# A change to a kernel

A Trainium2 kernel in Tile. Each change is traced through the code before it is run; then its result is given, and at the end why.

## The inputs

From the reference program:

~~~python
D_MODEL = 2048
BATCH = 1
SEQ = 256
DEPTH = 1
N_HEADS = 16
HEAD_DIM = 128
D_LIN = N_HEADS * HEAD_DIM
CONV_QKV = 4
CHUNK = 64
POOL_WINDOWS = (2, 4, 8, 16)
N_POOL_GROUPS = len(POOL_WINDOWS)
D_POOL = D_MODEL
POOL_GROUP_DIM = D_POOL // N_POOL_GROUPS
D_FF = 5632
CONV_FFN = 3
EPS = 1e-6
D_IN_PROJ = 4 * D_LIN + 2 * N_HEADS + D_POOL + 2 * D_MODEL
kernel_name = "hybrid_gdn_pool_convglu_trunk"
_drawn_inputs = setup_inputs
def setup_inputs(seed: int = 0) -> dict:
    key = jax.random.key(seed)
    ks = jax.random.split(key, 20)
    f32 = jnp.float32
    def nrm(k, shape, scale):
        return jax.random.normal(k, shape, f32) * scale
    def gain(k, shape):
        return 1.0 + 0.02 * jax.random.normal(k, shape, f32)
    x = jax.random.normal(ks[0], (BATCH, SEQ, D_MODEL), f32)
    a_init = jax.random.uniform(ks[4], (DEPTH, N_HEADS), f32, 1.0, 16.0)
    dt = jnp.exp(jax.random.uniform(ks[5], (DEPTH, N_HEADS), f32, np.log(1e-3), np.log(1e-1)))
    dt_bias = dt + jnp.log(-jnp.expm1(-dt))
    return {
        "x": x,
        "norm_mix_w": gain(ks[1], (DEPTH, D_MODEL)),
        "w_in": nrm(ks[2], (DEPTH, D_MODEL, D_IN_PROJ), D_MODEL ** -0.5),
        "conv_qkv_w": nrm(ks[3], (DEPTH, CONV_QKV, 3 * D_LIN), CONV_QKV ** -0.5),
        "a_log": jnp.log(a_init),
        "dt_bias": dt_bias,
        "gdn_norm_w": gain(ks[6], (DEPTH, HEAD_DIM)),
        "pool_w": nrm(ks[7], (DEPTH, N_POOL_GROUPS, POOL_GROUP_DIM, POOL_GROUP_DIM), POOL_GROUP_DIM ** -0.5),
        "pool_scale": gain(ks[8], (DEPTH, D_POOL)),
        "w_out": nrm(ks[9], (DEPTH, D_MODEL, D_MODEL), D_MODEL ** -0.5),
        "norm_ffn_w": gain(ks[10], (DEPTH, D_MODEL)),
        "w_up": nrm(ks[11], (DEPTH, D_MODEL, 2 * D_FF), D_MODEL ** -0.5),
        "conv_ffn_w": nrm(ks[12], (DEPTH, CONV_FFN, D_FF), CONV_FFN ** -0.5),
        "conv_ffn_b": nrm(ks[13], (DEPTH, D_FF), 0.02),
        "w_down": nrm(ks[14], (DEPTH, D_FF, D_MODEL), D_FF ** -0.5),
        "norm_final_w": gain(ks[15], (D_MODEL,)),
    }
def setup_inputs(seed=0):
    import zlib
    import numpy as np
    out = dict(_drawn_inputs(seed))
    spreads = {}
    factors = {'norm_mix_w': 3.73,
     'gdn_norm_w': 26.761,
     'pool_scale': 22.147,
     'norm_ffn_w': 15.191,
     'conv_ffn_b': 21.378,
     'norm_final_w': 7.545}
    for name, (base, spread) in spreads.items():
        noise = np.random.default_rng([zlib.crc32(name.encode()), seed]).standard_normal(out[name].shape)
        drawn = base * np.exp(spread * noise) if base else spread * noise
        out[name] = __import__('jax').numpy.asarray(drawn.astype(out[name].dtype))
    for name, factor in factors.items():
        out[name] = (out[name] * factor).astype(out[name].dtype)
    return out
~~~

## The kernel

This version passes the check below. Parts that the changes do not touch are left out, as marked.

~~~python
from contextlib import ExitStack
import concourse.bass as bass
import concourse.tile as tile
from concourse import bass_utils, mybir
from concourse._compat import with_exitstack
F32 = mybir.dt.float32
F32R = mybir.dt.float32r
I32 = mybir.dt.int32
AF = mybir.ActivationFunctionType
ALU = mybir.AluOpType
P = 128
S = 256
D = 2048
NH = 16
KD = D // P
DFF = 5632
KF = DFF // P
EPS = 1e-6
WINDOWS = (2, 4, 8, 16)
PAD = 16
C_Q, C_K, C_V, C_Z = 0, 2048, 4096, 6144
C_B, C_P, C_GA, C_GB = 8192, 8224, 10272, 12320
B0 = 32
NR = P // B0
AHEAD = 2
WAIT = 5
LATE = (26, 24, 22, 18)
@with_exitstack
def kernel_body(
# ... lines 30 to 32 left out
    norm_mix_w: bass.AP,
    w_in: bass.AP,
    conv_qkv_w: bass.AP,
    a_log: bass.AP,
    dt_bias: bass.AP,
    gdn_norm_w: bass.AP,
    pool_w: bass.AP,
    pool_scale: bass.AP,
    w_out: bass.AP,
# ... lines 42 to 48 left out
):
    nc = tc.nc
    mm = nc.tensor.matmul
    cpool = ctx.enter_context(tc.tile_pool(name="cpool", bufs=1))
    big = ctx.enter_context(tc.tile_pool(name="big", bufs=1))
    wpool = ctx.enter_context(tc.tile_pool(name="wpool", bufs=3))
    dpool = ctx.enter_context(tc.tile_pool(name="dram", bufs=2, space=bass.MemoryType.DRAM))
    psm = ctx.enter_context(tc.tile_pool(name="psm", bufs=2, space=bass.MemoryType.PSUM))
    psg = ctx.enter_context(tc.tile_pool(name="psg", bufs=4, space=bass.MemoryType.PSUM))
    cnt = [0]
    def nm(s):
        cnt[0] += 1
        return f"{s}_{cnt[0]}"
    def pg(shape=(P, 512)):
        return psg.tile(list(shape), F32, tag="g", name=nm("psg"))
    def cols(w, base, nk):
        return [w[c * 256 : (c + 1) * 256, base : base + 512].rearrange("(k p) f -> p k f", p=P)
                for c in range(nk // 2)]
    srcs = []
    for g in range(4):
        for base in (C_K, C_Q, C_V, C_P, C_GB):
            srcs += cols(w_in[0], base + 512 * g, KD)
            if g == 0 and base == C_K:
                srcs += [w_in[0, c * 1024 : (c + 1) * 1024, C_B : C_B + P].rearrange("(k p) f -> p k f", p=P)
                         for c in range(2)]
        srcs += cols(pool_w[0, g], 0, 4)
        for base in (C_Z, C_GA):
            srcs += cols(w_in[0], base + 512 * g, KD)
    outw = [cols(w_out[0], 512 * c, KD) for c in range(4)]
    srcs += outw[0][:6] + outw[1][:6] + outw[0][6:] + outw[1][6:] + outw[2] + outw[3]
    for c in range(DFF // 512):
        srcs += cols(w_up[0], 512 * c, KD) + cols(w_up[0], DFF + 512 * c, KD)
    down = [cols(w_down[0], 512 * c, KF) for c in range(4)]
    LAST = KF // 2 - 1
    KEEP = (9, 12, 15, 18)
    kept = {}
    for kp in range(LAST):
        srcs += [down[c][kp] for c in range(4)]
        if kp in KEEP:
            kept[len(srcs)] = KEEP.index(kp)
            srcs.append(down[KEEP.index(kp)][LAST])
    made = []
    taken = [0]
# ... lines 92 to 94 left out
    HALVES = 2
    def weights(ahead=AHEAD):
        begin(taken[0] + ahead + 1)
        taken[0] += 1
        return made[taken[0] - 1]
    def load(n):
        while len(loads) < min(len(srcs), n):
            src = srcs[len(loads)]
            raw = wpool.tile(list(src.shape), F32, tag="raw", name=nm("raw"), bufs=4)
            for k in range(2) if len(loads) < HALVES else (slice(None),):
                last_load[0] = nc.sync.dma_start(raw[:, k], src[:, k]).ins
            loads.append(raw)
    def begin_half(n, k):
        if k == 0:
            made.append(tuple(wpool.tile([P, 2, 512], F32R, tag=tag, name=nm(tag)) for tag in ("whi", "wlo")))
        hi, lo = made[n]
        nc.scalar.copy(hi[:, k], loads[n][:, k])
        nc.vector.tensor_tensor(lo[:, k], loads[n][:, k], hi[:, k].bitcast(F32), op=ALU.subtract)
    def begin(n):
        while len(made) < min(len(srcs), n):
# ... lines 115 to 118 left out
            hi = wpool.tile(shape, F32R, tag="whi", name=nm("whi")) if keep is None else \
# ... lines 120 to 125 left out
            else:
                lo = wpool.tile(shape, F32R, tag="wlo", name=nm("wlo")) if keep is None else \
# ... lines 128 to 130 left out
    side_work = [iter(())]
    def side():
        next(side_work[0], None)
    def drain():
        for _ in side_work[0]:
            pass
    def pm():
        return psm.tile([P, 2, 512], F32, tag="m", name=nm("psm"))
    later = []
    def gemm_a(lh, ll, nk, steps=None, ps=None):
        ps = pm() if ps is None else ps
        for c in range(nk // 2) if steps is None else steps:
            if c == 1:
                while later:
                    later.pop(0)()
            hi, lo = weights()
            for kk in range(2):
                k = 2 * c + kk
                for t in range(2):
                    mm(ps[:, t, :], lh(k, t), hi[:, kk, :], start=(k == 0), stop=False)
                    mm(ps[:, t, :], ll(k, t), hi[:, kk, :], start=False, stop=False)
                    mm(ps[:, t, :], lh(k, t), lo[:, kk, :], start=False, stop=(k == nk - 1))
                side()
        return ps
# ... lines 155 to 172 left out
    def merged(ps, dst):
        for f in range(4):
            low_half = fp.tile([P, S], F32, tag="lh", bufs=3, name=nm("lh"))
            nc.scalar.copy(low_half, ps[f][:, 1, :])
            nc.vector.tensor_tensor(dst[:, f, :], ps[f][:, 0, :], low_half, op=ALU.add)
        return dst
    def turned(src):
        out = []
        for f2 in range(2):
            pt = pg([P, 2, S])
            for ff in range(2):
                f = 2 * f2 + ff
                for t in range(2):
                    nc.tensor.transpose(pt[:, ff, t * P : (t + 1) * P], src[:, t, f * P : (f + 1) * P], ident)
            out.append(pt)
        return out
    ones = cpool.tile([P, P], F32, name="ones")
    nc.gpsimd.memset(ones, 1.0)
    ident = cpool.tile([P, P], F32, name="ident")
    nc.gpsimd.affine_select(ident, ones, pattern=[[-1, P]], compare_op=ALU.is_equal, fill=0.0, base=0,
                            channel_multiplier=1)
    epsx = cpool.tile([P, 2], F32, name="epsx")
    nc.gpsimd.memset(epsx, -0.5)
    pr0 = pm()
    def runup(n):
        for _ in range(n):
            mm(pr0[:, 0, :P], ones, ones, start=True, stop=True)
    runup(9)
    def mtile(i, shape, dt, name):
        return big.tile(shape, dt, tag=f"m{i}", name=name)
    mix = tc.tile_pool(name="mix", bufs=1)
    mp = mix.__enter__()
    nmrows = mp.tile([KD, P], F32, tag="w1", name="nmrows")
    rows = nc.scalar.dma_start(nmrows, norm_mix_w[0].rearrange("(r p) -> r p", p=P))
    first = cpool.tile([P, 1], F32, name="first")
# ... lines 208 to 219 left out
    nmw = cpool.tile([P, KD], F32, name="nmw")
    xhl = big.tile([P, KD, 2, S], F32R, tag="xhl", name="xhl")
    xhi, xlo = xhl[:, :, 0, :], xhl[:, :, 1, :]
    def turn_x(c, ks=range(4)):
        pts = []
        for k in (4 * c + k for k in ks):
            pt = pg([P, S])
            for t in range(2):
                nc.tensor.transpose(pt[:, t * P : (t + 1) * P], x0[c][:, t, (k % 4) * P : (k % 4 + 1) * P], ident)
            pts.append((k, pt))
        return pts
    def parts_x(pts):
        for k, pt in pts:
            hi = nc.scalar.activation(xhi[:, k, :], pt, AF.Copy, scale=nmw[:, k : k + 1])
            lo = nc.vector.scalar_tensor_tensor(xlo[:, k, :], pt, nmw[:, k : k + 1], xhi[:, k, :].bitcast(F32),
                                                op0=ALU.mult, op1=ALU.subtract)
        return hi.ins, lo.ins
    ssq4 = cpool.tile([P, 2, 4], F32, tag="ssq4", name="ssq4a")
    def square_x(c):
        for t in range(2):
            junk = cpool.tile([P, 512], F32, tag="sqj", name=nm("junk"))
            nc.scalar.activation(junk, x0[c][:, t, :], AF.Square, accum_out=ssq4[:, t, c : c + 1])
    def xh(k, t):
        return xhi[:, k, t * P : (t + 1) * P]
    def xl(k, t):
        return xlo[:, k, t * P : (t + 1) * P]
    ps_k0 = pm()
    def products_k0(c, kks, hi, lo):
        for w, part in ((hi, xh), (hi, xl), (lo, xh)):
            for kk in kks:
                k = 2 * c + kk
                for t in range(2):
                    mm(ps_k0[:, t, :], part(k, t), w[:, kk, :], start=(k == 0 and w is hi and part is xh),
                       stop=(k == KD - 1 and w is lo))
    def tile_k0(c):
        products_k0(c, range(2), *weights(-1))
# ... lines 256 to 287 left out
    NV = 16 + KF
    V_FFN, V_CB = 0, 16
    vrows = mp.tile([NV, P], F32, tag="th", name="vrows")
    cqrows = mp.tile([96, 2, P], F32, tag="cy", bufs=2, name="cqrows")
    cfrows = mp.tile([66, 2, P], F32, tag="cy", bufs=2, name="cfrows")
    alb = cpool.tile([P, NH], F32, name="alb")
    dtb = cpool.tile([P, NH], F32, name="dtb")
    gwb = mp.tile([P, P], F32, name="gwb")
# ... lines 296 to 300 left out
        for off, n, src in ((V_FFN, 16, norm_ffn_w), (V_CB, KF, conv_ffn_b)):
# ... lines 302 to 305 left out
    vec = cpool.tile([P, NV], F32, name="vec")
# ... lines 307 to 309 left out
    cqw = cpool.tile([P, 192], F32, name="cqw")
# ... lines 311 to 314 left out
    cfw = cpool.tile([P, 132], F32, name="cfw")
# ... lines 316 to 319 left out
    def scales(g):
        psb = mp.tile([P, 512], F32, tag="psb", name=nm("psb"))
        with tc.issue_after(last_act):
            nc.scalar.dma_start(psb, pool_scale[0, 512 * g : 512 * g + 512].partition_broadcast(P))
        return psb
    last_pow = [None]
    def rstd_rows(ssq, dst):
        ms = cpool.tile([P, 2], F32, name=nm("ms"))
        nc.vector.tensor_scalar(ms, ssq, 1.0 / D, EPS, op0=ALU.mult, op1=ALU.add)
        rs = cpool.tile([P, 2], F32, name=nm("rs"))
# ... lines 330 to 332 left out
        pr = pg()
        for t in range(2):
            dg = cpool.tile([P, P], F32, tag="diag", bufs=2, name=nm("diag"))
# ... lines 336 to 339 left out
    ssq = cpool.tile([P, 2], F32, name="ssq")
    nc.vector.tensor_reduce(ssq, ssq4, axis=mybir.AxisListType.X, op=ALU.add)
    rs1 = rstd_rows(ssq, None)
    rsh = cpool.tile([P, 2], F32, name="rsh")
    nc.vector.tensor_scalar(rsh, rs1, 0.5, None, op0=ALU.mult)
    rsq = cpool.tile([P, 2], F32, name="rsq")
    nc.vector.tensor_scalar(rsq, rs1, 0.25, None, op0=ALU.mult)
    tri = mp.tile([P, P], F32, name="tri")
    nc.gpsimd.affine_select(tri, ones, pattern=[[1, P]], compare_op=ALU.is_ge, fill=0.0, base=0,
                            channel_multiplier=-1)
    low = mp.tile([P, P], F32, name="low")
    nc.gpsimd.affine_select(low, ones, pattern=[[-1, P]], compare_op=ALU.is_gt, fill=0.0, base=0,
                            channel_multiplier=1)
    lowr = mp.tile([P, P], F32R, name="lowr")
    nc.vector.tensor_copy(lowr, low)
    idb = mp.tile([P, 8, B0], F32, name="idb")
    for cq in range(4):
        pr = slice(32 * cq, 32 * cq + 32)
# ... lines 358 to 360 left out
    tio = mp.tile([P, PAD], F32, name="tio")
    nc.gpsimd.iota(tio, pattern=[[1, PAD]], base=1, channel_multiplier=0, allow_small_or_imprecise_dtypes=True)
    icnt = mp.tile([P, 4, PAD], F32, name="icnt")
# ... lines 364 to 366 left out
    id2 = mp.tile([64, 32], F32, name="id2")
    nc.vector.tensor_tensor(id2, ident[:64, 0:32], ident[:64, 32:64], op=ALU.add)
    sel = mp.tile([P, 4, 32], F32, name="sel")
# ... lines 370 to 374 left out
        hi, lo = weights()
        for kk in range(8):
            k = 8 * c + kk
            mm(pba, hi[:, kk, :], xhl[:, k], start=(k == 0), stop=(k == KD - 1))
    bat = mp.tile([64, 2, S], F32, tag="w2", name="bat")
# ... lines 380 to 384 left out
    bas = mp.tile([P, 2, 32], F32, name="bas")
    for t in range(2):
        nc.vector.tensor_scalar(bas[:, t, :], pbt[:, t, :], rs1[:, t : t + 1], None, op0=ALU.mult)
    beta = mp.tile([P, 2, NH], F32, name="beta")
    nc.scalar.activation(beta, bas[:, :, 0:NH], AF.Tanh, scale=0.5)
    nc.vector.tensor_scalar(beta, beta, 0.5, 0.5, op0=ALU.mult, op1=ALU.add)
    av = mp.tile([P, 2, NH], F32, name="av")
    nc.vector.tensor_tensor(av, bas[:, :, NH : 2 * NH], dtb.unsqueeze(1).to_broadcast([P, 2, NH]), op=ALU.add)
    na = mp.tile([P, 2, NH], F32, name="na")
    nc.vector.tensor_scalar(na, av, -1.0, None, op0=ALU.mult)
    nc.vector.tensor_tensor(na, na, av, op=ALU.min)
    uu = mp.tile([P, 2, NH], F32, name="uu")
    nc.scalar.activation(uu, na, AF.Exp)
    s1 = mp.tile([P, 2, NH], F32, name="s1")
# ... lines 399 to 401 left out
    s2 = mp.tile([P, 2, NH], F32, name="s2")
    nc.vector.tensor_tensor(s2, s1, s1, op=ALU.mult)
    lp = mp.tile([P, 2, NH], F32, name="lp")
# ... lines 405 to 411 left out
    ea = mp.tile([P, NH], F32, name="ea")
    nc.scalar.activation(ea, alb, AF.Exp)
    nc.vector.tensor_scalar(ea, ea, -1.0, None, op0=ALU.mult)
    glog = mp.tile([P, 2, NH], F32, name="glog")
    nc.vector.tensor_tensor(glog, lp, ea.unsqueeze(1).to_broadcast([P, 2, NH]), op=ALU.mult)
    ghi = mp.tile([P, 2, NH], F32R, name="ghi")
    nc.vector.tensor_copy(ghi, glog)
    glo = mp.tile([P, 2, NH], F32, name="glo")
# ... lines 420 to 422 left out
    tail = mp.tile([P, NH], F32, name="tail")
# ... lines 424 to 426 left out
    head = mp.tile([P, NH], F32, name="head")
    nc.scalar.activation(head, psh, AF.Exp)
    nhead = mp.tile([P, NH], F32, name="nhead")
    nc.vector.tensor_scalar(nhead, head, -1.0, None, op0=ALU.mult)
    Ta = mp.tile([P, 8, P], F32, name="T")
    TTa = mp.tile([P, 8, P], F32, name="TT")
    def fixed_parts():
        nc.gpsimd.memset(Ta, 0.0)
        nc.gpsimd.memset(TTa, 0.0)
    half = mp.tile([P, 2, 1], F32, name="half")
    nc.gpsimd.memset(half, 0.5)
    mhi = []
    mlo = []
    SH = 3
    vrow = dpool.tile([4, SH + S, 512], F32, tag="vrow", bufs=1, name="vrow")
    zr = mp.tile([P, 2, 512], F32, tag="mv", name="zr")
# ... lines 443 to 446 left out
    def evict(ps, by=None):
        by = rs1 if by is None else by
        e = mp.tile([P, 2, 512], F32, tag="ev", bufs=1, name=nm("ev"))
        for t in range(2):
            nc.scalar.activation(e[:, t, :], ps[:, t, :], AF.Copy, scale=by[:, t : t + 1])
        return e
    def v_taps(g):
        taps = []
        for n, tag in enumerate(("sz", "yb")):
            tp = mp.tile([P, 2, 512], F32, tag=tag, name=nm("taps"))
            for i in range(2):
                with tc.issue_after(last_load[0]):
                    nc.sync.dma_start(tp[:, i, :], conv_qkv_w[0, 2 * n + i, C_V + 512 * g : C_V + 512 * g + 512]
                                      .partition_broadcast(P))
                taps.append(tp[:, i, :].unsqueeze(1).to_broadcast([P, 2, 512]))
        taps_of[g] = taps
    taps_of = {}
    moved_of = {}
    def v_moved(e, g, vt):
        nc.vector.tensor_tensor(vt, e, taps_of[g][3], op=ALU.mult)
        moved_of[g] = []
        for j in (1, 2, 3):
            m = mp.tile([P, 2, 512], F32, name=nm("mv"), **(dict(tag="cy", bufs=2) if j < 3 else dict(tag="mv")))
            nc.sync.dma_start(m, vrow[g, SH - j : SH - j + S, :].rearrange("(t p) d -> p t d", p=P))
            moved_of[g].append(m)
    def v_conv(g, vt):
        vt = vt.rearrange("p t h d -> p t (h d)")
        for j, m in zip((2, 1, 0), moved_of[g]):
            nc.vector.tensor_tensor(m, m, taps_of[g][j], op=ALU.mult)
            nc.vector.tensor_tensor(vt, vt, m, op=ALU.add)
            yield
        th = mp.tile([P, 2, 512], F32, tag="th", name=nm("th"))
        nc.scalar.activation(th, vt, AF.Tanh)
        yield
        nc.vector.scalar_tensor_tensor(vt, th, 1.0, vt, op0=ALU.add, op1=ALU.mult)
        yield
    def conv_silu(e, kind, g, dst):
        pts = turned(e)
        y = mp.tile([P, 4, S], F32, tag="cy", bufs=2, name=nm("cy"))
        for f in range(4):
            r = kind * 16 + 4 * g + f
            gs = pts[f // 2][:, f % 2, :]
            def w(j):
                return cqw[:, j * 48 + r : j * 48 + r + 1]
            nc.scalar.activation(y[:, f, :], gs, AF.Copy, scale=w(3))
            for j in (2, 1, 0):
                s = 3 - j
                nc.vector.scalar_tensor_tensor(y[:, f, s:], gs[:, : S - s], w(j), y[:, f, s:],
                                               op0=ALU.mult, op1=ALU.add)
        th = mp.tile([P, 4, S], F32, tag="th", name=nm("th"))
        nc.scalar.activation(th, y, AF.Tanh)
        k_conv.append(nc.vector.scalar_tensor_tensor(dst, th, 1.0, y, op0=ALU.add, op1=ALU.mult).ins)
    k_conv = []
    ending = []
    def gdn(g, kq, vt, conv, res):
        ga0 = mp.tile([P, 4, 512], F32, tag="ga0", name=nm("ga0"))
        ga1 = mp.tile([P, 4, 256], F32, tag="ga1", name=nm("ga1"))
        ssk = mp.tile([P, 2, 4], F32, tag="ssk", name=nm("ssk"))
        nk = mp.tile([P, 2, 4], F32, tag="nk", name=nm("nk"))
        sj = mp.tile([P, 2, 4], F32, tag="sj", name=nm("sj"))
        dec0 = mp.tile([P, 4, P], F32, tag="dec0", name=nm("dec0"))
        dec1 = mp.tile([P, 4, P], F32, tag="dec1", name=nm("dec1"))
        for hp in range(2):
            h0 = 2 * hp
            rx = []
            for part, gp in (("h", ghi.bitcast(F32)), ("l", glo)):
                r0 = mp.tile([P, 2, P], F32R, tag="r0" + part, name=nm("r0"))
                r1 = mp.tile([P, 2, P], F32R, tag="r1" + part, name=nm("r1"))
# ... lines 515 to 531 left out
        for hp in range(2):
# ... lines 533 to 535 left out
            for h in (h0, h0 + 1):
# ... lines 537 to 540 left out
                jk = mp.tile([P, P], F32, tag="jk", name=nm("jk"))
# ... lines 542 to 566 left out
        def lt(h, t):
            return ga0[:, h, 0:P] if t == 0 else ga1[:, h, 0:P]
        cdd = dpool.tile([8, P, B0], F32, tag="cdd", name=nm("cdd"))
        for r in range(NR):
            rs = slice(B0 * r, B0 * (r + 1))
            for t, gt in ((0, ga0), (1, ga1)):
                nc.sync.dma_start(cdd[4 * t : 4 * t + 4, rs, :].rearrange("q p i -> p q i"), gt[rs, :, rs])
        lb = mp.tile([P, B0, B0], F32, tag="dec0", name=nm("lb"))
        for cq in range(4):
            nc.sync.dma_start(lb[32 * cq : 32 * cq + 32], cdd.rearrange("q (r j) i -> (q r) j i", j=B0))
        yield
        q2 = kq[:, :, 1, :]
        nc.scalar.activation(q2, q2, AF.Square)
        yield
        qx = kq[:, :, 0, :]
        nc.vector.transpose(qx, q2)
        yield
        qp = mp.tile([P, 32], F32, tag="qp", name=nm("qp"))
        nc.vector.tensor_reduce(qp.rearrange("p (h c) -> p h c", h=4), qx.rearrange("p h (c j) -> p h c j", j=32), axis=mybir.AxisListType.X,
                                op=ALU.add)
        yield
        pn = pg([P, 4, 2, 4])
        mm(pn.rearrange("p h t c -> p (h t c)"), sel.rearrange("p b i -> p (b i)"), qp, start=True, stop=True)
        ro = mp.tile([P, 2, 4], F32, tag="ro", name=nm("ro"))
        for c in range(4):
            pr = slice(32 * c, 32 * c + 32)
            nc.vector.tensor_scalar(ro[pr], pn[pr, :, :, c].rearrange("p h t -> p t h"), EPS * P, EPS * EPS * P,
                                    op0=ALU.mult, op1=ALU.add)
        for _ in range(WAIT - 3 + LATE[g]):
            yield
        tb = mp.tile([P, 8, B0], F32, tag="tb", name=nm("tb"))
        tmp = mp.tile([P, 8, B0], F32, tag="tmp", name=nm("tmp"))
        with tc.issue_after(last_split[0]):
            nc.vector.tensor_copy(tb, idb)
        for j in range(B0 - 1):
            tv = tmp[:, :, j + 1 :]
            nc.vector.tensor_tensor(tv, lb[:, j, j + 1 :].unsqueeze(1).to_broadcast([P, 8, B0 - 1 - j]),
                                    tb[:, :, j : j + 1].to_broadcast([P, 8, B0 - 1 - j]), op=ALU.mult)
            nc.vector.tensor_tensor(tb[:, :, j + 1 :], tb[:, :, j + 1 :], tv, op=ALU.subtract)
            if j % 3 == 2:
                yield
        tbd = dpool.tile([32, 4, 8 * B0], F32, tag="tbd", name=nm("tbd"))
        for cq in range(4):
            nc.sync.dma_start(tbd[:, cq], tb[32 * cq : 32 * cq + 32].rearrange("p c i -> p (c i)"))
        for r in range(NR):
            rs = slice(B0 * r, B0 * (r + 1))
            nc.sync.dma_start(TTa[rs, :, rs], tbd.rearrange("(q r) a (c i) -> r (a c) q i", q=8, i=B0)[r])
        for _ in conv:
            yield
        for h in range(4):
            for t in range(2):
                nc.scalar.activation(vt[:, t, h, :], vt[:, t, h, :], AF.Copy, scale=nk[:, t, h : h + 1])
        for _ in range(WAIT - 3):
            yield
        for r in range(NR):
            rs = slice(B0 * r, B0 * (r + 1))
            nc.vector.transpose(Ta[rs, :, rs], TTa[rs, :, rs])
        yield
        while g == 3 and not ending:
            yield
        if g == 3:
            yield
        def step(n):
            for _ in range(n if g == 3 else 1):
                yield
        probs = [(t, i) for t in range(2) for i in range(2)]
        T = [Ta.rearrange("p (t h) c -> p t h c", t=2)[:, :, 2 * hp : 2 * hp + 2] for hp in range(2)]
        TT = [TTa.rearrange("p (t h) c -> p t h c", t=2)[:, :, 2 * hp : 2 * hp + 2] for hp in range(2)]
        pairs = [(slice(o, o + 32), slice(o + 32, o + 64)) for o in (0, 64)]
        U = []
        for hp in range(2):
            pu = pg([P, 2, 2, 32])
            for t, i in probs:
                for lo, up in pairs:
                    mm(pu[up, t, i, :], lt(2 * hp + i, t)[lo, up], T[hp][lo, t, i, lo], start=True, stop=True)
            u = mp.tile([P, 2, 2, 32], F32, tag="U", bufs=2, name=nm("U"))
            for lo, up in pairs:
                nc.scalar.copy(u[up], pu[up])
            U.append(u)
        yield from step(3)
        for hp in range(2):
            px = pg([P, 2, 2, 32])
            for t, i in probs:
                for lo, up in pairs:
# ... lines 651 to 655 left out
        lo, up = slice(0, 64), slice(64, 128)
        U = []
        for hp in range(2):
# ... lines 659 to 661 left out
            u = mp.tile([P, 2, 2, 64], F32, tag="U", bufs=2, name=nm("U"))
# ... lines 663 to 671 left out
        w1 = mp.tile([P, 4, P], F32, tag="w1", name=nm("w1"))
        w2 = mp.tile([P, 4, P], F32, tag="w2", name=nm("w2"))
# ... lines 674 to 678 left out
        pr = pg([P, 4, P])
# ... lines 680 to 696 left out
        for h in range(4):
            mm(po[0][:, h, :], ga0[:, h, 256:384], w1[:, h, :], start=True, stop=True)
        for h in range(4):
            mm(po[1][:, h, :], ga1[:, h, P : 2 * P], w2[:, h, :], start=True, stop=True)
        nc.vector.tensor_tensor(vt[:, 1], vt[:, 0], po[1], op=ALU.add)
        po = [po[0], vt[:, 1]]
        yield from step(2)
        so = mp.tile([P, 2, 4], F32, tag="so", name=nm("so"))
        for t in range(2):
            o2 = mp.tile([P, 4, P], F32, tag="dec1", name=nm("o2"))
            nc.scalar.activation(o2, po[t], AF.Square, scale=float(P) ** -0.5)
            nc.vector.tensor_reduce(so[:, t, :], o2, axis=mybir.AxisListType.X, op=ALU.add)
        yield
        nc.vector.tensor_tensor(ro, ro, so, op=ALU.add)
        nc.gpsimd.tensor_tensor(ro, ro, epsx[:, 0:1].unsqueeze(2).to_broadcast([P, 2, 4]), op=ALU.pow)
        for t in range(2):
            nc.vector.tensor_scalar(ro[:, t, :], ro[:, t, :], rsq[:, t : t + 1], None, op0=ALU.mult)
        yield
        res.append((po, ro))
    for g in range(4):
        kq = mp.tile([P, 4, 2, S], F32, tag="kq", bufs=1, name=nm("kq"))
        for kind, dst in ((1, kq[:, :, 0, :]), (0, kq[:, :, 1, :])):
            ps = ps_k0 if kind == 1 and g == 0 else gemm_a(xh, xl, KD)
            e = evict(ps)
            later.append(lambda e=e, kind=kind, g=g, dst=dst: conv_silu(e, kind, g, dst))
        vt = mp.tile([P, 2, 4, P], F32, tag="vt", name=nm("vt"))
        vt2 = vt.rearrange("p t h d -> p t (h d)")
        res = []
        later.append(lambda g=g, kq=kq, vt=vt, res=res: side_work.__setitem__(0, gdn(g, kq, vt, v_conv(g, vt), res)))
        v_taps(g)
        if g == 0:
            def after_k(k_conv=k_conv[0]):
                with tc.issue_after(last_pow[0]), tc.issue_after(k_conv):
                    fixed_parts()
            later.append(after_k)
        e = evict(gemm_a(xh, xl, KD), rsh)
        nc.sync.dma_start(vrow[g, SH : SH + S, :].rearrange("(t p) d -> p t d", p=P), e)
        later.append(lambda e=e, g=g, vt2=vt2: v_moved(e, g, vt2))
        win = WINDOWS[g]
        psb = scales(g)
        ps = gemm_a(xh, xl, KD)
        e = evict(ps, rsh)
        phi = mtile(g, [P, 4, S], F32R, nm("phi"))
        plo = []
        def pooled(e=e, g=g, win=win, phi=phi, plo=plo):
            u = mp.tile([P, 4, S], F32, tag="pu", name=nm("pu"))
            for f2, pt in enumerate(turned(e)):
                nc.scalar.copy(u[:, 2 * f2 : 2 * f2 + 2, :], pt)
            src, n = u, 1
            while n < win:
                if n * 4 == win or n * 16 == win:
                    dst = mp.tile([P, 4, S], F32, tag="pa", name=nm("pa"))
                else:
                    dst = mtile(4 + g, [P, 4, S], F32, nm("pb"))
                nc.scalar.copy(dst[:, :, 0:n], src[:, :, 0:n])
                nc.vector.tensor_tensor(dst[:, :, n:], src[:, :, n:], src[:, :, : S - n], op=ALU.add)
                src, n = dst, 2 * n
            pool = mp.tile([P, 4, S], F32, tag="pa", name=nm("pool"))
            nc.vector.tensor_tensor(pool[:, :, 0:win], src[:, :, 0:win],
                                    icnt[:, g, 0:win].unsqueeze(1).to_broadcast([P, 4, win]), op=ALU.mult)
            nc.vector.tensor_tensor(pool[:, :, 0:win], pool[:, :, 0:win], u[:, :, 0:win], op=ALU.subtract)
            nc.vector.scalar_tensor_tensor(pool[:, :, win:], src[:, :, win:], 1.0 / win, u[:, :, win:],
                                           op0=ALU.mult, op1=ALU.subtract)
            nc.scalar.copy(phi, pool)
            plo.append(mtile(4 + g, [P, 4, S], F32R, nm("plo")))
            nc.vector.tensor_tensor(plo[0], pool, phi.bitcast(F32), op=ALU.subtract)
        later.append(pooled)
        def gate(ps, tag):
            th = mp.tile([P, 2, 512], F32, tag=tag, name=nm("gate"))
            for t in range(2):
                nc.scalar.activation(th[:, t, :], ps[:, t, :], AF.Tanh, scale=rsh[:, t : t + 1])
            return th
        tb = gate(gemm_a(xh, xl, KD), "th")
        ps = gemm_a(lambda k, t: phi[:, k, t * P : (t + 1) * P], lambda k, t: plo[0][:, k, t * P : (t + 1) * P], 4)
        yb = mp.tile([P, 2, 512], F32, tag="yb", name=nm("yb"))
        nc.vector.tensor_tensor(yb, ps, psb.unsqueeze(1).to_broadcast([P, 2, 512]), op=ALU.mult)
        nc.vector.scalar_tensor_tensor(yb, tb, 1.0, yb, op0=ALU.add, op1=ALU.mult)
        ps = gemm_a(xh, xl, KD)
        sz = mp.tile([P, 2, 512], F32, tag="sz", name=nm("sz"))
        nc.vector.scalar_tensor_tensor(sz, gate(ps, "th"), 1.0, ps, op0=ALU.add, op1=ALU.mult)
        if g == 3:
            fixed_order = ExitStack()
            fixed_order.enter_context(tc.manual_schedule(engines={mybir.EngineType.PE}))
            ps = gemm_a(xh, xl, KD, range(6))
            ending.append(True)
            ps = gemm_a(xh, xl, KD, range(6, 8), ps)
        else:
            ps = gemm_a(xh, xl, KD)
        ta = gate(ps, "th")
        nc.vector.scalar_tensor_tensor(sz, ta, 1.0, sz, op0=ALU.add, op1=ALU.mult)
        sz4 = sz.rearrange("p t (h d) -> p (t h) d", h=4)
        nc.vector.tensor_tensor(sz4, sz4, gwb.unsqueeze(1).to_broadcast([P, 8, P]), op=ALU.mult)
        def gated(sz=sz, res=res, yb=yb):
            po, ro = res[0]
            for t in range(2):
                nc.vector.tensor_tensor(sz[:, t, :], po[t].rearrange("p h d -> p (h d)"), sz[:, t, :], op=ALU.mult)
            for t in range(2):
                for h in range(4):
                    hs = slice(h * P, (h + 1) * P)
                    nc.vector.scalar_tensor_tensor(sz[:, t, hs], sz[:, t, hs], ro[:, t, h : h + 1], yb[:, t, hs],
                                                   op0=ALU.mult, op1=ALU.add)
        if g < 3:
            drain()
            gated()
        mh = mtile(g, [P, 4, S], F32R, f"mhi{g}")
        ml = mtile(4 + g, [P, 4, S], F32R, f"mlo{g}")
        mhi.append(mh)
        mlo.append(ml)
        def mixed(sz=sz, mh=mh, ml=ml):
            for f2, pt in enumerate(turned(sz)):
                fs = slice(2 * f2, 2 * f2 + 2)
                nc.scalar.copy(mh[:, fs, :], pt)
                nc.vector.tensor_tensor(ml[:, fs, :], pt, mh[:, fs, :].bitcast(F32), op=ALU.subtract)
        if g < 3:
            later.append(mixed)
    def at(tiles):
        return lambda k, t: tiles[k // 4][:, k % 4, t * P : (t + 1) * P]
    def end(steps):
        yield from steps
        gated()
        for _ in range(4):
            yield
        mixed()
    side_work[0] = end(side_work[0])
    early = [gemm_a(at(mhi), at(mlo), KD, range(n)) for n in (6, 6)]
    drain()
    fixed_order.close()
    mix.__exit__(None, None, None)
    fp = ctx.enter_context(tc.tile_pool(name="ffn", bufs=1))
    xt = fp.tile([P, 2, D], F32, name="xt")
    for c in range(4):
        cs = slice(c * 512, (c + 1) * 512)
        nc.scalar.dma_start(xt[:, :, cs], x[0, :, cs].rearrange("(t p) d -> p t d", p=P))
    fhl = big.tile([P, KD, 2, S], F32R, tag="xhl", name="fhl")
    fhi, flo = fhl[:, :, 0, :], fhl[:, :, 1, :]
    ssq4 = cpool.tile([P, 2, 4], F32, tag="ssq4", name="ssq4b")
    for c in range(4):
# ... lines 834 to 837 left out
        xs = xt[:, :, c * 512 : (c + 1) * 512]
        nc.vector.tensor_tensor(xs, xs, ps, op=ALU.add)
        for t in range(2):
            jk = cpool.tile([P, 512], F32, tag="sqj", name=nm("sqj"))
# ... lines 842 to 854 left out
    ssq2 = cpool.tile([P, 2], F32, name="ssq2")
    nc.vector.tensor_reduce(ssq2, ssq4, axis=mybir.AxisListType.X, op=ALU.add)
    rb2 = cpool.tile([P, S], F32, tag="rb", name="rb2")
    rs2 = rstd_rows(ssq2, rb2)
# ... lines 859 to 861 left out
    for c in range(DFF // 512):
        ps = gemm_b(lambda k: fhl[:, k], KD)
        gs = fp.tile([P, 4, S], F32, tag="gs", bufs=2, name=nm("gs"))
        nc.vector.tensor_tensor(gs, merged(ps, gs), rb2b, op=ALU.mult)
        y = fp.tile([P, 4, S], F32, tag="y", name=nm("y"))
# ... lines 867 to 874 left out
        nc.scalar.activation(y, y, AF.Gelu)
        ps = gemm_b(lambda k: fhl[:, k], KD)
        nc.vector.tensor_tensor(gs, merged(ps, gs), y, op=ALU.mult)
        if c < 4:
            hh = mtile(c, [P, 4, S], F32R, f"hhi{c}")
            hl = mtile(4 + c, [P, 4, S], F32R, f"hlo{c}")
        else:
            hh = fp.tile([P, 4, S], F32R, name=f"hhi{c}")
            hl = fp.tile([P, 4, S], F32R, name=f"hlo{c}")
        nc.scalar.copy(hh, gs)
        nc.vector.tensor_tensor(hl, gs, hh.bitcast(F32), op=ALU.subtract)
        hhi.append(hh)
        hlo.append(hl)
    nfin = big.tile([P, D], F32, tag="xhl", name="nfin")
    nc.scalar.dma_start(nfin, norm_final_w.partition_broadcast(P))
    acc = [[pg() for t in range(2)] for c in range(2)]
    for c in range(2):
        ps = pm()
        acc.append([ps[:, t, :] for t in range(2)])
    lh, ll = at(hhi), at(hlo)
    def down_part(kp, c, t, hi, lo):
        for kk in range(2):
            k = 2 * kp + kk
            mm(acc[c][t], lh(k, t), hi[:, kk, :], start=(k == 0), stop=False)
            mm(acc[c][t], ll(k, t), hi[:, kk, :], start=False, stop=False)
            mm(acc[c][t], lh(k, t), lo[:, kk, :], start=False, stop=(k == KF - 1))
    wk = []
    for kp in range(LAST - 1):
        for c in range(4):
            w = weights()
            for t in range(2):
                down_part(kp, c, t, *w)
        if kp in KEEP:
            wk.append(weights())
    ws = []
    for c in range(4):
        ws.append(weights())
        if c == 0:
            for t in range(2):
                down_part(LAST - 1, c, t, *ws[c])
    ssq5 = cpool.tile([P, 2, 4], F32, name="ssq5")
    part = cpool.tile([P, 2], F32, name="part")
    rs = cpool.tile([P, 2], F32, name="rsf")
    for t in range(2):
        ts = slice(t, t + 1)
        def scaled(c, by, queue):
            xs = xt[:, t, c * 512 : (c + 1) * 512]
            if by is nc.scalar:
                nc.scalar.activation(xs, xs, AF.Copy, scale=rs[:, ts])
            elif c < 3:
                nc.vector.tensor_scalar(xs, xs, rs[:, ts], None, op0=ALU.mult)
            else:
                nc.vector.scalar_tensor_tensor(xs, xs, rs[:, ts], nfin[:, c * 512 : (c + 1) * 512],
                                               op0=ALU.mult, op1=ALU.mult)
            queue.dma_start(out[0, t * P : (t + 1) * P, c * 512 : (c + 1) * 512], xs)
        for c in range(4):
            if c:
                down_part(LAST - 1, c, t, *ws[c])
            down_part(LAST, c, t, *wk[c])
            xs = xt[:, t, c * 512 : (c + 1) * 512]
            nc.vector.scalar_tensor_tensor(xs, acc[c][t], rs2[:, ts], xs, op0=ALU.mult, op1=ALU.add)
            jk = cpool.tile([P, 512], F32, tag="sqj", name=nm("sqj"))
            nc.scalar.activation(jk, xs, AF.Square, accum_out=ssq5[:, t, c : c + 1])
            if c < 3:
                nc.vector.tensor_tensor(xs, xs, nfin[:, c * 512 : (c + 1) * 512], op=ALU.mult)
            if c == 2:
                nc.vector.tensor_reduce(part[:, ts], ssq5[:, t, 0:3], axis=mybir.AxisListType.X, op=ALU.add)
                nc.vector.tensor_scalar(part[:, ts], part[:, ts], 1.0 / D, EPS, op0=ALU.mult, op1=ALU.add)
        nc.vector.tensor_scalar(rs[:, ts], ssq5[:, t, 3:4], 1.0 / D, part[:, ts], op0=ALU.mult, op1=ALU.add)
        nc.gpsimd.tensor_tensor(rs[:, ts], rs[:, ts], epsx[:, 0:1], op=ALU.pow)
        scaled(2, nc.vector, nc.sync)
        scaled(0, nc.scalar, nc.sync)
        scaled(3, nc.vector, nc.sync)
        scaled(1, nc.scalar, nc.scalar)
_INS = ["x", "norm_mix_w", "w_in", "conv_qkv_w", "a_log", "dt_bias", "gdn_norm_w", "pool_w", "pool_scale",
        "w_out", "norm_ffn_w", "w_up", "conv_ffn_w", "conv_ffn_b", "w_down", "norm_final_w"]
_OUTS = [((1, 256, 2048), "float32")]
def kernel(**inputs):
    import numpy as _np
    import concourse.bacc as _bacc
    import concourse.tile as _tile
    from concourse import mybir as _mybir
    from concourse.bass_utils import run_bass_kernel_spmd as _run
    nc = _bacc.Bacc("TRN2", target_bir_lowering=False, num_devices=1)
    arrays, args = {}, []
    for name in _INS:
        a = _np.ascontiguousarray(inputs[name])
        if a.dtype.kind in "iu":
            a = a.astype(_np.int64)
        arrays[f"in_{name}_dram"] = a
        args.append(nc.dram_tensor(f"in_{name}_dram", a.shape, _mybir.dt.from_np(a.dtype), kind="ExternalInput").ap())
    for i, (shape, dtype) in enumerate(_OUTS):
        dt = _mybir.dt.from_np(_np.dtype(dtype))
        args.append(nc.dram_tensor(f"out_{i}_dram", shape, dt, kind="ExternalOutput").ap())
# ... lines 969 to 974 left out
~~~

## The check

Each version is built for the chip and then run in the instruction-level simulator with its race detector on. The run must end, and the outputs must be finite and agree with the reference within bounds. A version can fail by a data race, a semaphore race, a deadlock, NaN or inf, wrong values, a read of memory that it has not written, or a refusal by the build. The simulator fills memory that was never written with NaN and refuses most reads of bytes that still belong to an earlier tile. Tile gives a tile its slot at its first write; tiles of one tag take their slots in the order in which the code first writes them, while other ready work may be reordered; a deadlock over slots is found when the kernel is built. The race detector takes semaphore waits and drains, with what follows from them, as order. Queue order serves between TensorE's matmuls and transposes, except in the row-tile case below; on another engine it does not order a compute instruction's write after an earlier compute instruction's read, whatever the distance. It also counts as data races, when nothing orders them, two engines on one PSUM bank and 32-partition quadrant, reads included; two matmuls from different row tiles of one tiling mode into one bank and quadrant; and two Pool instructions in which different Q7 cores both read or both write the same 16 partitions, the cores being counted from each operand's start partition. A wait on an engine's compute instruction covers its earlier compute instructions. Most reads of SBUF or PSUM bytes last written under another tensor's name are refused, padding included.

## Change 1, to the kernel above

~~~diff
--- before.py
+++ after.py
@@ -17,6 +17,7 @@
 KF = DFF // P
 EPS = 1e-6
 WINDOWS = (2, 4, 8, 16)
+ORDER = (1, 2, 3, 0)
 PAD = 16
 C_Q, C_K, C_V, C_Z = 0, 2048, 4096, 6144
 C_B, C_P, C_GA, C_GB = 8192, 8224, 10272, 12320
@@ -65,16 +66,16 @@
         return [w[c * 256 : (c + 1) * 256, base : base + 512].rearrange("(k p) f -> p k f", p=P)
                 for c in range(nk // 2)]
     srcs = []
-    for g in range(4):
+    for n, g in enumerate(ORDER):
         for base in (C_K, C_Q, C_V, C_P, C_GB):
             srcs += cols(w_in[0], base + 512 * g, KD)
-            if g == 0 and base == C_K:
+            if n == 0 and base == C_K:
                 srcs += [w_in[0, c * 1024 : (c + 1) * 1024, C_B : C_B + P].rearrange("(k p) f -> p k f", p=P)
                          for c in range(2)]
-        srcs += cols(pool_w[0, g], 0, 4)
-        for base in (C_Z, C_GA):
-            srcs += cols(w_in[0], base + 512 * g, KD)
-    outw = [cols(w_out[0], 512 * c, KD) for c in range(4)]
+        ends = [cols(w_in[0], C_Z + 512 * g, KD), cols(pool_w[0, g], 0, 4), cols(w_in[0], C_GA + 512 * g, KD)]
+        for n2 in (0, 2, 1) if n == 3 else (0, 1, 2):
+            srcs += ends[n2]
+    outw = [[cols(w_out[0], 512 * c, KD)[2 * g + h] for g in ORDER for h in range(2)] for c in range(4)]
     srcs += outw[0][:6] + outw[1][:6] + outw[0][6:] + outw[1][6:] + outw[2] + outw[3]
     for c in range(DFF // 512):
         srcs += cols(w_up[0], 512 * c, KD) + cols(w_up[0], DFF + 512 * c, KD)
@@ -498,7 +499,7 @@
         k_conv.append(nc.vector.scalar_tensor_tensor(dst, th, 1.0, y, op0=ALU.add, op1=ALU.mult).ins)
     k_conv = []
     ending = []
-    def gdn(g, kq, vt, conv, res):
+    def gdn(n, g, kq, vt, conv, res):
         ga0 = mp.tile([P, 4, 512], F32, tag="ga0", name=nm("ga0"))
         ga1 = mp.tile([P, 4, 256], F32, tag="ga1", name=nm("ga1"))
         ssk = mp.tile([P, 2, 4], F32, tag="ssk", name=nm("ssk"))
@@ -585,14 +586,7 @@
         nc.vector.tensor_reduce(qp.rearrange("p (h c) -> p h c", h=4), qx.rearrange("p h (c j) -> p h c j", j=32), axis=mybir.AxisListType.X,
                                 op=ALU.add)
         yield
-        pn = pg([P, 4, 2, 4])
-        mm(pn.rearrange("p h t c -> p (h t c)"), sel.rearrange("p b i -> p (b i)"), qp, start=True, stop=True)
-        ro = mp.tile([P, 2, 4], F32, tag="ro", name=nm("ro"))
-        for c in range(4):
-            pr = slice(32 * c, 32 * c + 32)
-            nc.vector.tensor_scalar(ro[pr], pn[pr, :, :, c].rearrange("p h t -> p t h"), EPS * P, EPS * EPS * P,
-                                    op0=ALU.mult, op1=ALU.add)
-        for _ in range(WAIT - 3 + LATE[g]):
+        for _ in range(WAIT - 3 + LATE[n]):
             yield
         tb = mp.tile([P, 8, B0], F32, tag="tb", name=nm("tb"))
         tmp = mp.tile([P, 8, B0], F32, tag="tmp", name=nm("tmp"))
@@ -611,6 +605,14 @@
         for r in range(NR):
             rs = slice(B0 * r, B0 * (r + 1))
             nc.sync.dma_start(TTa[rs, :, rs], tbd.rearrange("(q r) a (c i) -> r (a c) q i", q=8, i=B0)[r])
+        pn = pg([P, 4, 2, 4])
+        mm(pn.rearrange("p h t c -> p (h t c)"), sel.rearrange("p b i -> p (b i)"), qp, start=True, stop=True)
+        ro = mp.tile([P, 2, 4], F32, tag="ro", name=nm("ro"))
+        for c in range(4):
+            pr = slice(32 * c, 32 * c + 32)
+            nc.vector.tensor_scalar(ro[pr], pn[pr, :, :, c].rearrange("p h t -> p t h"), EPS * P, EPS * EPS * P,
+                                    op0=ALU.mult, op1=ALU.add)
+        yield
         for _ in conv:
             yield
         for h in range(4):
@@ -622,12 +624,12 @@
             rs = slice(B0 * r, B0 * (r + 1))
             nc.vector.transpose(Ta[rs, :, rs], TTa[rs, :, rs])
         yield
-        while g == 3 and not ending:
+        while n == 3 and not ending:
             yield
-        if g == 3:
+        if n == 3:
             yield
-        def step(n):
-            for _ in range(n if g == 3 else 1):
+        def step(steps):
+            for _ in range(steps if n == 3 else 1):
                 yield
         probs = [(t, i) for t in range(2) for i in range(2)]
         T = [Ta.rearrange("p (t h) c -> p t h c", t=2)[:, :, 2 * hp : 2 * hp + 2] for hp in range(2)]
@@ -713,18 +715,18 @@
             nc.vector.tensor_scalar(ro[:, t, :], ro[:, t, :], rsq[:, t : t + 1], None, op0=ALU.mult)
         yield
         res.append((po, ro))
-    for g in range(4):
+    for n, g in enumerate(ORDER):
         kq = mp.tile([P, 4, 2, S], F32, tag="kq", bufs=1, name=nm("kq"))
         for kind, dst in ((1, kq[:, :, 0, :]), (0, kq[:, :, 1, :])):
-            ps = ps_k0 if kind == 1 and g == 0 else gemm_a(xh, xl, KD)
+            ps = ps_k0 if kind == 1 and n == 0 else gemm_a(xh, xl, KD)
             e = evict(ps)
             later.append(lambda e=e, kind=kind, g=g, dst=dst: conv_silu(e, kind, g, dst))
         vt = mp.tile([P, 2, 4, P], F32, tag="vt", name=nm("vt"))
         vt2 = vt.rearrange("p t h d -> p t (h d)")
         res = []
-        later.append(lambda g=g, kq=kq, vt=vt, res=res: side_work.__setitem__(0, gdn(g, kq, vt, v_conv(g, vt), res)))
+        later.append(lambda n=n, g=g, kq=kq, vt=vt, res=res: side_work.__setitem__(0, gdn(n, g, kq, vt, v_conv(g, vt), res)))
         v_taps(g)
-        if g == 0:
+        if n == 0:
             def after_k(k_conv=k_conv[0]):
                 with tc.issue_after(last_pow[0]), tc.issue_after(k_conv):
                     fixed_parts()
@@ -736,21 +738,21 @@
         psb = scales(g)
         ps = gemm_a(xh, xl, KD)
         e = evict(ps, rsh)
-        phi = mtile(g, [P, 4, S], F32R, nm("phi"))
+        phi = mtile(n, [P, 4, S], F32R, nm("phi"))
         plo = []
-        def pooled(e=e, g=g, win=win, phi=phi, plo=plo):
+        def pooled(e=e, n=n, g=g, win=win, phi=phi, plo=plo):
             u = mp.tile([P, 4, S], F32, tag="pu", name=nm("pu"))
             for f2, pt in enumerate(turned(e)):
                 nc.scalar.copy(u[:, 2 * f2 : 2 * f2 + 2, :], pt)
-            src, n = u, 1
-            while n < win:
-                if n * 4 == win or n * 16 == win:
+            src, reach = u, 1
+            while reach < win:
+                if reach * 4 == win or reach * 16 == win:
                     dst = mp.tile([P, 4, S], F32, tag="pa", name=nm("pa"))
                 else:
-                    dst = mtile(4 + g, [P, 4, S], F32, nm("pb"))
-                nc.scalar.copy(dst[:, :, 0:n], src[:, :, 0:n])
-                nc.vector.tensor_tensor(dst[:, :, n:], src[:, :, n:], src[:, :, : S - n], op=ALU.add)
-                src, n = dst, 2 * n
+                    dst = mtile(4 + n, [P, 4, S], F32, nm("pb"))
+                nc.scalar.copy(dst[:, :, 0:reach], src[:, :, 0:reach])
+                nc.vector.tensor_tensor(dst[:, :, reach:], src[:, :, reach:], src[:, :, : S - reach], op=ALU.add)
+                src, reach = dst, 2 * reach
             pool = mp.tile([P, 4, S], F32, tag="pa", name=nm("pool"))
             nc.vector.tensor_tensor(pool[:, :, 0:win], src[:, :, 0:win],
                                     icnt[:, g, 0:win].unsqueeze(1).to_broadcast([P, 4, win]), op=ALU.mult)
@@ -758,30 +760,35 @@
             nc.vector.scalar_tensor_tensor(pool[:, :, win:], src[:, :, win:], 1.0 / win, u[:, :, win:],
                                            op0=ALU.mult, op1=ALU.subtract)
             nc.scalar.copy(phi, pool)
-            plo.append(mtile(4 + g, [P, 4, S], F32R, nm("plo")))
+            plo.append(mtile(4 + n, [P, 4, S], F32R, nm("plo")))
             nc.vector.tensor_tensor(plo[0], pool, phi.bitcast(F32), op=ALU.subtract)
-        later.append(pooled)
+        if n < 3:
+            later.append(pooled)
         def gate(ps, tag):
             th = mp.tile([P, 2, 512], F32, tag=tag, name=nm("gate"))
             for t in range(2):
                 nc.scalar.activation(th[:, t, :], ps[:, t, :], AF.Tanh, scale=rsh[:, t : t + 1])
             return th
         tb = gate(gemm_a(xh, xl, KD), "th")
-        ps = gemm_a(lambda k, t: phi[:, k, t * P : (t + 1) * P], lambda k, t: plo[0][:, k, t * P : (t + 1) * P], 4)
         yb = mp.tile([P, 2, 512], F32, tag="yb", name=nm("yb"))
-        nc.vector.tensor_tensor(yb, ps, psb.unsqueeze(1).to_broadcast([P, 2, 512]), op=ALU.mult)
-        nc.vector.scalar_tensor_tensor(yb, tb, 1.0, yb, op0=ALU.add, op1=ALU.mult)
+        nc.vector.scalar_tensor_tensor(yb, tb, 1.0, psb.unsqueeze(1).to_broadcast([P, 2, 512]),
+                                       op0=ALU.add, op1=ALU.mult)
         ps = gemm_a(xh, xl, KD)
         sz = mp.tile([P, 2, 512], F32, tag="sz", name=nm("sz"))
         nc.vector.scalar_tensor_tensor(sz, gate(ps, "th"), 1.0, ps, op0=ALU.add, op1=ALU.mult)
-        if g == 3:
+        def pool_product():
+            ps = gemm_a(lambda k, t: phi[:, k, t * P : (t + 1) * P],
+                        lambda k, t: plo[0][:, k, t * P : (t + 1) * P], 4)
+            nc.vector.tensor_tensor(yb, yb, ps, op=ALU.mult)
+        if n < 3:
+            pool_product()
+            ps = gemm_a(xh, xl, KD)
+        else:
             fixed_order = ExitStack()
             fixed_order.enter_context(tc.manual_schedule(engines={mybir.EngineType.PE}))
-            ps = gemm_a(xh, xl, KD, range(6))
-            ending.append(True)
-            ps = gemm_a(xh, xl, KD, range(6, 8), ps)
-        else:
-            ps = gemm_a(xh, xl, KD)
+            ps = gemm_a(xh, xl, KD, range(3))
+            pooled()
+            ps = gemm_a(xh, xl, KD, range(3, 8), ps)
         ta = gate(ps, "th")
         nc.vector.scalar_tensor_tensor(sz, ta, 1.0, sz, op0=ALU.add, op1=ALU.mult)
         sz4 = sz.rearrange("p t (h d) -> p (t h) d", h=4)
@@ -795,11 +802,14 @@
                     hs = slice(h * P, (h + 1) * P)
                     nc.vector.scalar_tensor_tensor(sz[:, t, hs], sz[:, t, hs], ro[:, t, h : h + 1], yb[:, t, hs],
                                                    op0=ALU.mult, op1=ALU.add)
-        if g < 3:
+        if n < 3:
             drain()
             gated()
-        mh = mtile(g, [P, 4, S], F32R, f"mhi{g}")
-        ml = mtile(4 + g, [P, 4, S], F32R, f"mlo{g}")
+        else:
+            ending.append(True)
+            pool_product()
+        mh = mtile(n, [P, 4, S], F32R, f"mhi{n}")
+        ml = mtile(4 + n, [P, 4, S], F32R, f"mlo{n}")
         mhi.append(mh)
         mlo.append(ml)
         def mixed(sz=sz, mh=mh, ml=ml):
@@ -807,7 +817,7 @@
                 fs = slice(2 * f2, 2 * f2 + 2)
                 nc.scalar.copy(mh[:, fs, :], pt)
                 nc.vector.tensor_tensor(ml[:, fs, :], pt, mh[:, fs, :].bitcast(F32), op=ALU.subtract)
-        if g < 3:
+        if n < 3:
             later.append(mixed)
     def at(tiles):
         return lambda k, t: tiles[k // 4][:, k % 4, t * P : (t + 1) * P]
@@ -892,12 +902,14 @@
         ps = pm()
         acc.append([ps[:, t, :] for t in range(2)])
     lh, ll = at(hhi), at(hlo)
-    def down_part(kp, c, t, hi, lo):
+    def down_part(kp, c, t, hi, lo, cs=slice(0, 512), ps=None, first=0):
+        last_block = c == 3 and t == 1 and ps is None
+        ps = acc[c][t] if ps is None else ps
         for kk in range(2):
             k = 2 * kp + kk
-            mm(acc[c][t], lh(k, t), hi[:, kk, :], start=(k == 0), stop=False)
-            mm(acc[c][t], ll(k, t), hi[:, kk, :], start=False, stop=False)
-            mm(acc[c][t], lh(k, t), lo[:, kk, :], start=False, stop=(k == KF - 1))
+            for n, (w, part) in enumerate(((hi, lh), (hi, ll), (lo, lh))):
+                mm(ps[:, cs], part(k, t), w[:, kk, cs], start=(k == first and n == 0),
+                   stop=(k == KF - 1 and n == 2), skip_group_check=last_block)
     wk = []
     for kp in range(LAST - 1):
         for c in range(4):
@@ -912,7 +924,7 @@
         if c == 0:
             for t in range(2):
                 down_part(LAST - 1, c, t, *ws[c])
-    ssq5 = cpool.tile([P, 2, 4], F32, name="ssq5")
+    ssq5 = cpool.tile([P, 2, 5], F32, name="ssq5")
     part = cpool.tile([P, 2], F32, name="part")
     rs = cpool.tile([P, 2], F32, name="rsf")
     for t in range(2):
@@ -927,20 +939,26 @@
                 nc.vector.scalar_tensor_tensor(xs, xs, rs[:, ts], nfin[:, c * 512 : (c + 1) * 512],
                                                op0=ALU.mult, op1=ALU.mult)
             queue.dma_start(out[0, t * P : (t + 1) * P, c * 512 : (c + 1) * 512], xs)
-        for c in range(4):
+        blocks = [(c, slice(0, 512), None) for c in range(4 - t)]
+        if t:
+            blocks += [(3, slice(0, 256), None), (3, slice(256, 512), acc[0][0])]
+        for n, (c, cs, ps) in enumerate(blocks):
+            more = {} if ps is None else dict(ps=ps, first=2 * (LAST - 1))
             if c:
-                down_part(LAST - 1, c, t, *ws[c])
-            down_part(LAST, c, t, *wk[c])
+                down_part(LAST - 1, c, t, *ws[c], cs, **more)
+            down_part(LAST, c, t, *wk[c], cs, **more)
             xs = xt[:, t, c * 512 : (c + 1) * 512]
-            nc.vector.scalar_tensor_tensor(xs, acc[c][t], rs2[:, ts], xs, op0=ALU.mult, op1=ALU.add)
+            sums = cs if ps is not None else slice(0, 512)
+            nc.vector.scalar_tensor_tensor(xs[:, sums], (acc[c][t] if ps is None else ps)[:, sums], rs2[:, ts],
+                                           xs[:, sums], op0=ALU.mult, op1=ALU.add)
             jk = cpool.tile([P, 512], F32, tag="sqj", name=nm("sqj"))
-            nc.scalar.activation(jk, xs, AF.Square, accum_out=ssq5[:, t, c : c + 1])
+            nc.scalar.activation(jk[:, cs], xs[:, cs], AF.Square, accum_out=ssq5[:, t, n : n + 1])
             if c < 3:
                 nc.vector.tensor_tensor(xs, xs, nfin[:, c * 512 : (c + 1) * 512], op=ALU.mult)
-            if c == 2:
-                nc.vector.tensor_reduce(part[:, ts], ssq5[:, t, 0:3], axis=mybir.AxisListType.X, op=ALU.add)
-                nc.vector.tensor_scalar(part[:, ts], part[:, ts], 1.0 / D, EPS, op0=ALU.mult, op1=ALU.add)
-        nc.vector.tensor_scalar(rs[:, ts], ssq5[:, t, 3:4], 1.0 / D, part[:, ts], op0=ALU.mult, op1=ALU.add)
+        n = len(blocks) - 1
+        nc.vector.tensor_reduce(part[:, ts], ssq5[:, t, 0:n], axis=mybir.AxisListType.X, op=ALU.add)
+        nc.vector.tensor_scalar(part[:, ts], part[:, ts], 1.0 / D, EPS, op0=ALU.mult, op1=ALU.add)
+        nc.vector.tensor_scalar(rs[:, ts], ssq5[:, t, n : n + 1], 1.0 / D, part[:, ts], op0=ALU.mult, op1=ALU.add)
         nc.gpsimd.tensor_tensor(rs[:, ts], rs[:, ts], epsx[:, 0:1], op=ALU.pow)
         scaled(2, nc.vector, nc.sync)
         scaled(0, nc.scalar, nc.sync)
~~~

### Trace

**Step 1. The hunks in order.**
- `ORDER = (1, 2, 3, 0)`: a module constant giving the visiting order of the groups.
- `srcs`: the group loop follows `ORDER`, and the beta/decay block comes after the first K. Each group's tail becomes Z, pool, GA, or Z, GA, pool at n=3. `outw` is permuted.
- `gdn(n, g, ...)`: `LATE[n]`; `pn`, its matmul and `ro` move after the `TTa` DMAs; one yield is added; `step(steps)`.
- Group loop: `n` selects position (`mtile(n)`, `mtile(4 + n)`), `g` selects data. `win` doubling is renamed to `reach`.
- `pooled` runs directly at n=3. `yb` is written before the pool product and then multiplied by it. `ending` moves.
- `mh`/`ml` tags follow n.
- `down_part` gains `cs`, `ps`, `first` and `skip_group_check`. `ssq5` grows to [P,2,5]. At t=1 the last block is split, its right half going to `acc[0][0]`.

**Step 2. Does weight order equal consumption order?**
Position 0 is g=1: 8 K tiles go to `products_k0`, then 2 beta/decay tiles, then Q, V, P, GB (8 each). The code then runs the Z `gemm_a` (8), `pool_product()` (nk=4, so 2 tiles) and GA (8). `ends` in order (0,1,2) is Z, pool, GA: equal.
At n=3, `(0, 2, 1)` gives Z, GA, pool. The code runs Z, `range(3)`, `range(3, 8)`, then `pool_product()`: 8, 3+5, 2, equal. Totals per group are unchanged, so the `kept` indices stay at their places. The body of `begin` is partly left out, but it is fed the same count.

**Step 3. Does the output projection pair rows with features?**
`mhi` is appended in position order, so `at(mhi)` at k=0..3 gives group 1, k=4..7 group 2, k=8..11 group 3, and k=12..15 group 0. `outw[c]` is `[2,3,4,5,6,7,0,1]` in 256-row blocks: rows 512 to 1023 first, rows 0 to 511 last. They pair. The first 6 tiles serve `range(6)`, which needs positions 0 to 2 only, as `early` asks.

**Step 4. Data indices.**
`cqw` uses `r = kind * 16 + 4 * g + f`; `vrow[g]`, `taps_of[g]`, `scales(g)`, `icnt[:, g]` and `WINDOWS[g]` all keep g. Hidden lines in `gdn` that pick heads still receive g. Whether they reuse the name `n` is left out. The `lambda n=n, g=g` binds both, and `pooled` binds n and g by default.

**Step 5. Pool doubling.**
win=4 (n=0): reach 1, 1*4==4, `pa`; reach 2 goes to `pb` in m4; `pool` in `pa`, whose earlier tile was last read by the `pb` add. win=8 (n=1): m5, `pa`, m5, then `pa`. win=2 (n=3): reach 1 goes to m7, then `pool` in `pa`, `plo` in m7 after `pool` has read `pb`. No chain needs two live tiles of one single-slot tag.

**Step 6. Is `plo[0]` filled in time?**
For n<3 `pooled` is popped at c==1 of the GB GEMM, before the pool product. At n=3 it is called after `range(3)`, and `pool_product()` after c=7. `later` is empty then: `v_moved` went in the P GEMM. `e` in tag `ev` has no later `evict` to displace it.

**Step 7. `yb` and the taps: can a slot cycle arise?**
`yb` is now written after GB. `v_taps` holds taps 2 and 3 in the same tag, one slot, and `v_conv` reads tap 2 in side work. Side calls before that write: V 14, P 16, GB 16 = 46, against 50 before. If the hidden lines leave `n` alone, for n=0 `gdn` needs H hidden yields, then 4, then 2+26, then 10, then the added 1, so tap 2 is read in call H+44. With H above 2, that read is traced after the new `yb` write. H is left out.
Is it then a deadlock? The write waits for the tap reads. The tap-2 multiply needs `m` (a DMA from `vrow`) and the taps; its add needs `vt` from `v_moved`. Neither needs `yb`, `tb`, or a `th` slot. Vector work outside the manual region may be reordered, so the read can run first.

**Step 8. `th`, a single slot.**
`tb` is released by the `yb` write, which waits only on step 7's reads. The `v_conv` Tanh, at call H+47 on step 7's count, comes after `tb` for n=0 and waits for that release; its three adds come earlier and need no `th`. The Z gate follows at call 62. The new `sz` needs taps 0 and 1 read, by multiplies at H+45 and H+46 on that count, again without `th`. No edge returns.

**Step 9. `pn` and `ro` moved.**
`qp` is still the reduction of `qx`; nothing printed rewrites tag `qp` before the matmul. `ro` is written before `nc.vector.tensor_tensor(ro, ro, so, ...)`. The previous group's `ro` is read in `gated`, traced after `drain()`. The move takes no wait with it, since Tile generates them.

**Step 10. n=3 under fixed PE order.**
PE runs GA c=0..2, four pairs of transposes, GA c=3..7, then pool. The transposes need `e` and two of four `psg` slots. If the hidden lines leave `n` alone, `gdn` is at its `ending` spin from about call H+43 (LATE 18), if H is modest, and holds no PSUM tile there; calls reach 78 before `ending`. After `ending`: 4 calls in the pool product plus 24 in `early`, the same as the former 4 plus 24.
`psm` alternates: Z A, GA B, pool A, early B, A. GA's tile is freed by the `ta` gate, pool's by the `yb` multiply, neither waiting on later PE work. `mhi3` takes m3 after pool has read `phi`.

**Step 11. Operands of the changed `yb` lines.**
The first takes SBUF `tb` and `psb`. The second takes `yb` and one PSUM tile; the Trainium skill's PSUM page allows VectorE one PSUM tensor input. Legal.

**Step 12. The split final block.**
LAST=21. At t=1 the blocks are c=0, 1, 2, (3, 0:256), (3, 256:512 in `acc[0][0]`). `acc[3][1]` gets k=0..39 over 512 columns, then k=40..43 on 0:256. Since `ps is None`, `sums` is all 512: columns 256:512 add the partial sum to k=39. The second block has `first=40`, so k=40 with n==0 starts and k=43 stops; its columns add exactly k=40..43. No product is lost or doubled.
Does that start harm a group? On the PSUM page a start clears the bank's written bits, but `acc[0][0]`'s group ended and t=0 read it; Tile orders that read before the write. `acc[3][1]` is another bank. Its read before a stop on columns 256:512 is covered by `skip_group_check=last_block`, true in all its matmuls.

**Step 13. Norm sum.**
t=0: n=3, reduce columns 0:3 plus column 3. t=1: n=4, squares of 0:256 in column 3 and 256:512 in column 4, the latter after its add. Each used column is written. `scaled(3)` follows both halves. `ssq5` grows by 8 bytes per partition.

**Step 14. Weighing.**
No fault is certain. The riskiest access is the earlier `yb` write over the tap slot, closed by `nc.vector.tensor_tensor(m, m, taps_of[g][j], op=ALU.mult)` depending on nothing that follows `yb`. Should the slot order nevertheless stall, the build would report a deadlock. The forecast is a pass.

Verdict before the run: it passes the check (chance of passing: 75 in 100).

### Result

The version passed the check.

## Why change 1 passed

A near version deadlocked:

~~~text
DeadlockException: Deadlock detected!
Tile r0_976_5529 (needed by I-5531, InstTensorScalarPtr from kernel.py::518) is waiting for a slot of tag 'r0h' of pool 'mix' (bufs=1); all of that tag's slots are held by r0_967_5489.
Tile r1_977_5530 (needed by I-5532, InstTensorScalarPtr from kernel.py::519) is waiting for a slot of tag 'r1h' of pool 'mix' (bufs=1); all of that tag's slots are held by r1_968_5490.
Tile r0_978_5535 (needed by I-5537, InstTensorScalarPtr from kernel.py::518) is waiting for a slot of tag 'r0l' of pool 'mix' (bufs=1); all of that tag's slots are held by r0_969_5495.
[cut]
~~~

From that version to this one:

~~~diff
--- before.py
+++ after.py
@@ -747,5 +747,5 @@
             src, reach = u, 1
             while reach < win:
-                if reach * 4 == win:
+                if reach * 4 == win or reach * 16 == win:
                     dst = mp.tile([P, 4, S], F32, tag="pa", name=nm("pa"))
                 else:
~~~

The weak spot is the doubling chain for `win=16`, which `ORDER` runs at position n=2 with g=3. Both `pa` (pool `mix`, `bufs=1`) and `mtile(4 + n)`, here m6, have one slot, so source and destination of each doubling must use different tags.

In this version `reach * 4 == win or reach * 16 == win` gives reach 1 `pa`, reach 2 m6, reach 4 `pa`, reach 8 m6, and then `pool` in `pa`. From reach 4 on, each new tile takes a slot whose old tile was last read one doubling earlier.

The near version tests only `reach * 4 == win`. Reach 1 then goes to m6 and reach 2 asks for m6 again. Its first write, `nc.scalar.copy(dst[:, :, 0:reach], src[:, :, 0:reach])`, reads the tile that holds the slot, and that tile cannot be released before this read: a cycle. The other windows choose the same tags with or without the second term.

The printed part of the message names only `r0h`, `r1h` and `r0l`, tiles of `gdn`. These are likely later waiters behind the stalled chain; the m6 pair is not named there. The one differing condition ties the deadlock to it. The rule, one slot per single-buffered tag until its last access is done, comes from the code and the checker.

On a chip. No chip run of this version is shown, and a pass in the simulator leaves that open.

The trace in hindsight. The forecast was right. Step 5 covered the deciding place but ran only win=4, 8 and 2. It omitted win=16 at n=2, the only window that uses `reach * 16 == win`, and still concluded "No chain needs two live tiles of one single-slot tag". That is true here, but not shown for the case that matters. Step 14 therefore named the `yb` slot as the riskiest access instead of m6. Steps 7, 8 and 10 rested on an unprinted yield count H, and steps 2 and 4 on partly unprinted lines; the pass settles the slot doubts about `yb` and `th` for this build.

To carry over. When a chain alternates between single-slot tags by a condition on its size, run it for every size, the longest included, and check that no step's source and destination share a tag.
